# A change to a kernel

A Trainium2 kernel in raw Bass. Each change is traced through the code before it is run; then its result is given, and at the end why.

## The inputs

From the reference program:

~~~python
D_MODEL = 2048
BATCH = 1
SEQ = 256
DEPTH = 1
MEM_LEN = 256
EPS = 1e-6
NEG_INF = -1e30
ROPE_THETA = 500000.0
Q_BLOCK = 128
DA_HEADS = 8
DA_DK = 64
DA_DV = 2 * DA_DK
NSA_HEADS = 16
NSA_GROUPS = 4
NSA_HPG = NSA_HEADS // NSA_GROUPS
NSA_DK = 64
CMP_LEN = 32
CMP_STRIDE = 16
CMP_HIDDEN = 128
SEL_LEN = 64
SEL_TOPK = 16
WINDOW = 512
FORCE_BONUS = 100.0
ROPE_DIM = DA_DK // 4
X_HEADS = 4
X_DH = 128
PEER_HEADS = 8
PEER_NKEYS = 128
PEER_EXPERTS = PEER_NKEYS * PEER_NKEYS
PEER_DQ = 256
PEER_TOPK = 16
PEER_CHUNK = 128
SPLIT_SIZES = (DA_HEADS * 2 * DA_DK, DA_HEADS * 2 * DA_DK, DA_HEADS * DA_DV,
               NSA_HEADS * NSA_DK, 6 * NSA_GROUPS * NSA_DK, NSA_HEADS * 3, 2 * D_MODEL)
IN_COLS = sum(SPLIT_SIZES)
SPLIT_POINTS = [int(o) for o in np.cumsum(SPLIT_SIZES)[:-1]]
kernel_name = 'hybrid_diffattn_nsa_peer_block'
~~~

The reference program's inputs, by name, type and shape:

~~~text
x: float32 [1, 256, 2048]
mem: float32 [1, 256, 2048]
positions: int32 [1, 256]
norm_mix_g: float32 [1, 2048]
w_in: float32 [1, 2048, 9776]
da_lambda_q1: float32 [1, 64]
da_lambda_k1: float32 [1, 64]
da_lambda_q2: float32 [1, 64]
da_lambda_k2: float32 [1, 64]
da_subln_g: float32 [1, 128]
nsa_cmp_pos: float32 [1, 32, 64]
nsa_cmpk_w1: float32 [1, 2048, 128]
nsa_cmpk_w2: float32 [1, 128, 64]
nsa_cmpv_w1: float32 [1, 2048, 128]
nsa_cmpv_w2: float32 [1, 128, 64]
w_branch_da: float32 [1, 1024, 2048]
w_branch_nsa: float32 [1, 1024, 2048]
w_out: float32 [1, 2048, 2048]
norm_x_g: float32 [1, 2048]
norm_mem_g: float32 [1, 2048]
w_xq: float32 [1, 2048, 512]
w_xkv: float32 [1, 2048, 1024]
w_xo: float32 [1, 512, 2048]
norm_ffn_g: float32 [1, 2048]
peer_wq: float32 [1, 2048, 2048]
peer_keys1: float32 [1, 128, 128]
peer_keys2: float32 [1, 128, 128]
peer_u: float32 [1, 16384, 2048]
peer_v: float32 [1, 16384, 2048]
norm_final_g: float32 [2048]
~~~

## The kernel

This version passes the check below. Parts that the changes do not touch are left out, as marked.

~~~python
import math
from contextlib import ExitStack
import numpy as np
import concourse.bass as bass
from concourse import mybir
F32 = mybir.dt.float32
U32 = mybir.dt.uint32
I32 = mybir.dt.int32
F32R = mybir.dt.float32r
ALU = mybir.AluOpType
ACT = mybir.ActivationFunctionType
AX = mybir.AxisListType
P = 128
D = 2048
S = 256
C = S // P
KT = D // P
NW = 512
PIECES = 8
# ... lines 20 to 25 stand in the diff
N_H, N_G, N_DK = 16, 4, 64
ZQ, ZK, ZV, NQ, NKV = 0, 1024, 2048, 3072, 4096
QKV_COLS = NKV + 6 * N_G * N_DK
NG_COLS = N_H * 3
BG = QKV_COLS + NG_COLS
K_CMP, V_CMP, K_SEL, V_SEL, K_WIN, V_WIN = (NKV + 256 * n for n in range(6))
ATT_SCALE = DA_DK ** -0.5
# ... lines 33 to 41 left out
T_KV, T_QKV, T_NG, T_BG, T_BR, T_WO, T_XQ, T_XO, T_PQ = 0, 2, 13, 14, 22, 26, 30, 31, 32
N_TILES = 36
N_QKV, N_BG, N_BR, N_WO, N_PQ = 11, 8, 4, 4, 4
# ... lines 45 to 47 left out
G_OT, G_MIX, G_X2, G_QX, G_OX, G_X3, G_PQ = 64, 72, 80, 88, 90, 92, 100
# ... lines 49 to 53 left out
RES_KB = 157
# ... lines 55 to 60 left out
class Chain:
    def __init__(self, eng, sem):
        self.eng, self.sem, self.n, self.var, self.per = eng, sem, 0, None, 0
    def __call__(self, ins):
        self.n += 1
        ins.then_inc(self.sem, 1)
        self.eng.wait_ge(self.sem, self.n if self.var is None else self.var * self.per + self.n)
    def loop(self, var, per):
        self.var, self.per, self.first = var, per, self.n
    def end(self, trips):
        assert self.n - self.first == self.per, (self.n - self.first, self.per)
        self.n += self.per * (trips - 1)
        self.var = None
def block_program(nc, x, mem, positions, norm_mix_g, w_in, lq1, lk1, lq2, lk2, subln_g, cmp_pos, ck1, ck2,
# ... lines 75 to 77 left out
    with ctx:
        def sb(name, shape, dt=F32):
            return ctx.enter_context(nc.sbuf_tensor(name, shape, dt))
        def sem(name):
# ... lines 82 to 90 left out
        xr = at_kb("xr", 48, [P, 2, KT, S], F32R)
# ... lines 92 to 94 left out
        orr = at_kb("orr", RES_KB, [P, 2, KT, S], F32R)
# ... lines 96 to 105 left out
        stage_a = big[:, 1024:2048].rearrange("p (c n) -> p c n", c=C)
# ... lines 107 to 131 left out
        oxr = xr[:, :, 0:X_H, :]
# ... lines 133 to 136 left out
        vmem = sb("vmem", [P, C, NW])
# ... lines 138 to 148 left out
        vc = sb("vc", [N_CMP, N_G * N_DK])
        lamb = sb("lamb", [P, 8])
        subg = sb("subg", [P, DA_DV])
        pos_i = sb("pos_i", [P, C], I32)
        rope = sb("rope", [P, 6, C, ROPE_HALF])
        inv = sb("inv", [P, ROPE_HALF])
        ssq = sb("ssq", [P, 12])
# ... lines 156 to 162 stand in the diff
        rec = sb("rec", [P, 8])
        coef = sb("coef", [P, 4])
        tmp3 = sb("tmp3", [P, 3 * N_DK])
        cs = sb("cs", [P, C, 2, N_CMP])
        cmx = sb("cmx", [P, 4])
        csum = sb("csum", [P, 4])
        vmem_flat = vmem[:, :, :].rearrange("p c n -> p (c n)")
# ... lines 170 to 193 left out
        psum = ctx.enter_context(nc.psum_tensor("banks", [P, 8 * NW], F32))
        B = [psum[:, n * NW:(n + 1) * NW] for n in range(8)]
        vacc = psum[:, 4 * NW:8 * NW]
        mem_landed = [sem(f"mem_landed{c}") for c in range(C)]
        x_landed, small_landed, w1_landed, gmem_landed, gmix_landed, gx_landed, h_landed = map(sem, (
            "x_landed", "small_landed", "w1_landed", "gmem_landed", "gmix_landed", "gx_landed", "h_landed"))
        grow_landed, gfin_landed, out_landed = map(sem, ("grow_landed", "gfin_landed", "out_landed"))
        w_landed = [sem(f"w_landed{r}") for r in range(WR)]
        w_hi, w_split, w_used = sem("w_hi"), sem("w_split"), sem("w_used")
        hi_done = sem("hi_done")
        acc0_ready = sem("acc0_ready")
        nacc0_ready = sem("nacc0_ready")
        acc_free = [sem(f"acc_free{c}") for c in range(C)]
        nacc_free = [sem(f"nacc_free{c}") for c in range(C)]
        tp_ready = [sem(f"tp_ready{b}") for b in range(2)]
        tp_free = [sem(f"tp_free{b}") for b in range(2)]
        consts_ready, sq_done, ms_done, rstd_done, xn_done = map(sem, ("consts_ready", "sq_done", "ms_done", "rstd_done", "xn_done"))
        dve_steps, act_steps, pool_steps = map(sem, ("dve_steps", "act_steps", "pool_steps"))
        angle_ready, sin_done, ng_ready, gn_tanh, gn_done, rope_done = map(sem, ("angle_ready", "sin_done", "ng_ready", "gn_tanh", "gn_done", "rope_done"))
        lam_in, lam_exp = sem("lam_in"), sem("lam_exp")
        blk_ready, hid_ready, hid_done, cmp_ready, cmp_done = map(sem, ("blk_ready", "hid_ready", "hid_done", "cmp_ready", "cmp_done"))
        staged, sc_ready, sc_free, nm_ready, exp_done = map(sem, ("staged", "sc_ready", "sc_free", "nm_ready", "exp_done"))
# ... lines 216 to 222 stand in the diff
        v_landed = [sem(f"v_landed{r}") for r in range(RING)]
        dot_done, v_used, route_scores, route_exp, gelu_done, ga_ready, diag_ready, vacc_free, y_done = map(
            sem, ("dot_done", "v_used", "route_scores", "route_exp", "gelu_done", "ga_ready", "diag_ready", "vacc_free", "y_done"))
        x_v = x[0].rearrange("(c p) d -> p c d", p=P)
        mem_v = mem[0].rearrange("(c p) d -> p c d", p=P)
        out_v = out[0].rearrange("(c p) d -> p c d", p=P)
        N_SMALL = 12
        def pieces_of(m):
            return m.rearrange("(s k p) n -> s p k n", k=KS, p=P)
        block = ctx.enter_context(nc.Block())
        @block.sync
        def _(sp):
            for c in range(C):
                sp.dma_start(mn[:, c, :], mem_v[:, c, :]).then_inc(mem_landed[c], 16)
            sp.dma_start(gmem, norm_mem_g[0].partition_broadcast(P)).then_inc(gmem_landed, 16)
            def load(n, tile, src, cols=NW):
                sp.wait_ge(w_split, tile * PIECES + (n + 1))
                sp.dma_start(wraw[:, n % WR, :, 0:cols], src).then_inc(w_landed[n % WR], 16)
            kv, wi = pieces_of(w_xkv[0]), pieces_of(w_in[0])
            for t in range(2):
                for n in range(PIECES):
                    load(n, T_KV + t, kv[n][:, :, t * NW:(t + 1) * NW])
                    if t == 0 and n == WR - 1:
                        sp.dma_start(xn, x_v).then_inc(x_landed, 16)
                        sp.dma_start(gmix, norm_mix_g[0].partition_broadcast(P)).then_inc(gmix_landed, 16)
            with sp.Fori(0, N_QKV) as i:
                for n in range(PIECES):
                    load(n, i + T_QKV, wi[n][:, :, bass.ds(i * NW, NW)])
            for n in range(PIECES):
                load(n, T_NG, wi[n][:, :, QKV_COLS:BG], NG_COLS)
            for b in range(2):
                sp.wait_ge(tp_ready[b], (G_CMP - 2 + b) // 2 + 1)
            for t, m in enumerate((ck1, cv1)):
                sp.dma_start(w1[:, t, :, :], m[0].rearrange("(l d) h -> d l h", d=64)).then_inc(w1_landed, 16)
            with sp.Fori(0, N_BG) as i:
                for n in range(PIECES):
                    load(n, i + T_BG, wi[n][:, :, bass.ds(i * NW + BG, NW)])
            br = (pieces_of(w_bda[0]), pieces_of(w_bnsa[0]))
            with sp.Fori(0, N_BR) as i:
# ... lines 262 to 270 stand in the diff
                sp.wait_ge(tp_ready[b], (G_X2 - 2 + b) // 2 + 1)
            sp.dma_start(gx, norm_x_g[0].partition_broadcast(P)).then_inc(gx_landed, 16)
            sp.dma_start(grow, norm_ffn_g[0].partition_broadcast(P)).then_inc(grow_landed, 16)
            xq, xo = pieces_of(w_xq[0]), pieces_of(w_xo[0])
            for n in range(PIECES):
                load(n, T_XQ, xq[n])
            for n in range(PIECES):
                load(n, T_XO, xo[n % 2][:, :, n // 2 * NW:(n // 2 + 1) * NW])
            pq = pieces_of(peer_wq[0])
            with sp.Fori(0, N_PQ) as i:
                for n in range(PIECES):
                    load(n, i + T_PQ, pq[n][:, :, bass.ds(i * NW, NW)])
            sp.wait_ge(w_split, N_TILES * PIECES + WR)
            sp.dma_start(gfin[:, :], norm_final_g.partition_broadcast(P)).then_inc(gfin_landed, 16)
            for c in range(C):
                sp.wait_ge(y_done, c + 1)
                sp.dma_start(out_v[:, c, :], xn3[:, c, :]).then_inc(out_landed, 16)
            sp.wait_ge(out_landed, 16 * C)
        @block.gpsimd
        def _(pool):
            link = Chain(pool, pool_steps)
            link(nc.gpsimd.memset(ident[:, :], 0.0))
            nc.gpsimd.affine_select(out=ident[:, :], in_=ident[:, :], compare_op=ALU.not_equal, fill=1.0, base=0,
                                    pattern=[[-1, P]], channel_multiplier=1).then_inc(consts_ready, 1)
            nc.gpsimd.memset(nhalf[:, :], -0.5).then_inc(consts_ready, 1)
            link(nc.gpsimd.memset(causal[:, :], 0.0))
            nc.gpsimd.affine_select(out=causal[:, :], in_=causal[:, :], compare_op=ALU.is_ge, fill=NEG, base=P,
# ... lines 298 to 300 left out
            for m, fill in ((cm_add, NEG), (cm_mul, 0.0)):
                nc.gpsimd.affine_select(out=m[:, :, :], in_=m[:, :, :], compare_op=ALU.is_ge, fill=fill,
# ... lines 303 to 306 left out
            def rsqrt(n, cols=C):
                pool.wait_ge(ms_done, n + 1)
                nc.gpsimd.tensor_tensor(rstd[:, 2 * n:2 * n + cols], msq[:, 2 * n:2 * n + cols], nhalf[:, 0:cols],
                                        ALU.pow).then_inc(rstd_done, 1)
# ... lines 311 to 315 left out
            with pool.Fori(0, N_G) as g:
                for j in range(2):
                    last_q = (11, 14)[j]
                    pool.wait_ge(tp_ready[0], g * 5 + last_q - (1 if j else 0))
                    pool.sem_inc(pool_turns, 1)
                    nc.gpsimd.tensor_copy(dqk[:, :, 0, :], z[:, :, bass.ds(g * 256 + (ZQ + 128 * j), 128)])
                    nc.gpsimd.tensor_copy(dqk[:, :, 1, :], z[:, :, bass.ds(g * 256 + (ZK + 128 * j), 128)]).then_inc(staged, 1)
                    pool.wait_ge(tp_ready[1], g * 5 + last_q - (1 if j else 0))
                    pool.sem_inc(pool_turns, 1)
                    nc.gpsimd.tensor_copy(nqs[:, :, :], z[:, :, bass.ds(g * 256 + (NQ + 128 * j), 128)]).then_inc(staged, 1)
# ... lines 326 to 333 stand in the diff
                if has_v:
                    if not (isinstance(u, int) and u == 1):
                        pool.wait_ge(v_used, u * 16 + (RING - 32))
                        pool.sem_inc(pool_turns, 1)
                    nc.gpsimd.tensor_copy(idx_v[1 - par][:, :], idx_u[1 - par][:, :]).then_inc(idx_v_ready, 1)
                    pool.wait_ge(idx_v_ready, u)
                    pool.sem_inc(pool_turns, 1)
# ... lines 341 to 343 left out
                for j in range(PK):
                    r = j % RING
                    if has_u:
                        pool.wait_ge(dot_done, u * 16 + (j + 1))
                        pool.sem_inc(pool_turns, 1)
                        nc.gpsimd.indirect_dma_start(u_ring[:, r, :], None, peer_u[0],
                                                     bass.IndirectOffsetOnAxis(ap=idx_u[par][:, j:j + 1], axis=0)).then_inc(u_landed[r], 16)
                    if has_v:
                        pool.wait_ge(v_used, u * 16 + (j + 1 - 16))
                        pool.sem_inc(pool_turns, 1)
                        nc.gpsimd.indirect_dma_start(v_ring[:, r, :], None, peer_v[0],
                                                     bass.IndirectOffsetOnAxis(ap=idx_v[1 - par][:, j:j + 1], axis=0)).then_inc(v_landed[r], 16)
            step(0, True, False, 0)
            pool.wait_ge(w_used, N_TILES * PIECES + WR)
            step(1, True, True, 1)
            with pool.Fori(0, PH - 1) as i:
                step(0, True, True, i * 2 + 2)
                step(1, True, True, i * 2 + 3)
            step(0, False, True, UNITS)
# ... lines 363 to 365 left out
        def _(pe):
# ... lines 367 to 372 left out
            def evacuated(n, g=None):
                if g is None:
                    pe.wait_ge(tp_free[n % 2], n // 2 + 2)
                else:
                    pe.wait_ge(tp_free[n % 2], g * (ATT_GROUPS // 2) + (G_ATT // 2 + n // 2 + 2))
            def transposes(n, tiles, g=None):
                bank = tp_begin(n, g)
                pe.sem_inc(pe_turns, 1)
                for src, col in tiles:
                    p, m = src.shape
                    last = nc.tensor.transpose(bank[0:m, col:col + p], src, ident[0:p, 0:p])
                last.then_inc(tp_ready[n % 2], 1)
            def part(tile, acc, n, lhs, bank=0, first=0, final=PIECES - 1, cols=NW):
                pe.wait_ge(w_split, tile * PIECES + (n + 1 + WR))
                for c in range(C):
                    if n == first:
                        pe.wait_ge((acc_free if bank == 0 else nacc_free)[c], acc + 1)
                    for k in range(KS):
                        hi, lo = (lhs[:, t, (n - first) * KS + k, c * P:(c + 1) * P] for t in range(2))
                        w_h, w_l = (ws[:, n % WR, t, k, 0:cols] for t in range(2))
                        dst = B[bank + c][:, 0:cols]
                        nc.tensor.matmul(dst, hi, w_h, start=(n == first and k == 0), stop=False)
                        nc.tensor.matmul(dst, hi, w_l, start=False, stop=False)
                        last = nc.tensor.matmul(dst, lo, w_h, start=False, stop=(n == final and k == KS - 1))
                    if c == C - 1:
                        last.then_inc(w_used, 1)
                    elif n == final:
                        last.then_inc(acc0_ready if bank == 0 else nacc0_ready, 1)
# ... lines 401 to 460 left out
            def values(U, products):
                pe.wait_ge(at_ready, U + 2)
                pe.wait_ge(ev_done, U + 1)
# ... lines 464 to 468 left out
            with pe.Fori(0, N_G) as g:
                for j in range(2):
                    T1, T2, CS, TC = ((0, 1, 4, 5), (6, 7, 8, 9))[j]
                    step = g * 2 + j
                    U = [g * 12 + (6 * j + u) for u in range(6)]
                    def fill(n):
                        part(step + T_BG, step + T_BG, n, xr)
                    def S_(u):
                        c = u % 2
                        nk = (c + 1) * P
                        if u < 2:
                            score(U[u], u, c, [(dT[64 * m:64 * m + 64, 0, c * P:(c + 1) * P], dT[64 * m:64 * m + 64, 1, 0:nk]) for m in range(2)],
                                  step * 2 + (c + 1))
                        else:
                            score(U[u], u, c, [(nqT[:, u // 2 - 1, c * P:(c + 1) * P], kT[:, m, 0:nk]) for m in range(2)])
                    def TP(u):
                        c = u % 2
                        if u < 2:
                            probs_T(U[u], u, c + 1, da_ready, step * 2 + (c + 1))
                        else:
                            probs_T(U[u], u, 2 * (c + 1), exp_done, U[u] + 1 + LAG)
                    def PV(u):
                        c = u % 2
                        a = at[0][:, u % 2, :]
                        kcs = range(c + 1)
                        if u < 2:
                            values(U[u], [(B[7][:, 0:P], [(a[:, kc * P:(kc + 1) * P], z[:, kc, bass.ds(g * 256 + (ZV + 128 * j), 128)]) for kc in kcs])])
                        else:
                            if u == 2:
                                evacuated(TC, g)
                            values(U[u], [
                                (B[7][:, 0:64], [(pcT[:, u // 2 - 1, c * P:(c + 1) * P], vc[:, bass.ds(g * 64, 64)])]),
                                (B[7][:, 64:128], [(a[:, kc * P:(kc + 1) * P], z[:, kc, bass.ds(g * 64 + V_SEL, 64)]) for kc in kcs]),
                                (B[7][:, 128:192], [(a[:, (c + 1 + kc) * P:(c + 2 + kc) * P], z[:, kc, bass.ds(g * 64 + V_WIN, 64)]) for kc in kcs])])
# ... lines 503 to 510 left out
                    fill(0)
                    evacuated(T1, g)
                    S_(0), S_(1)
                    evacuated(T2, g)
                    if j == 0:
                        evacuated(2, g)
                        evacuated(3, g)
                    bank = tp_begin(CS, g)
                    pe.sem_inc(pe_turns, 1)
                    for c in range(C):
                        for t in range(2):
                            last = nc.tensor.matmul(bank[:, (2 * c + t) * N_CMP:(2 * c + t + 1) * N_CMP],
# ... lines 523 to 542 stand in the diff
                c, hf = n // 2, n % 2
# ... lines 544 to 569 stand in the diff
                evacuated(G_X2 + n)
            whole(T_XQ, xr)
            pe.wait_ge(act_steps, 6)
            for c in range(C):
                transposes(G_QX + c, [(stage_b[:, c, t * P:(t + 1) * P], t * P) for t in range(X_H)])
            for c in range(C):
                evacuated(G_QX + c)
                pe.wait_ge(nacc_free[c], 1 + N_BR)
# ... lines 578 to 588 left out
            for c in range(C):
                pe.wait_ge(ev_done, 48 + 2 * c + 2 + 1)
                transposes(G_OX + c, [(ox[:, c, t * P:(t + 1) * P], t * P) for t in range(X_H)])
            for c in range(C):
                evacuated(G_OX + c)
            for n in range(PIECES):
                part(T_XO, T_XO + n // 2, n, oxr, first=n // 2 * 2, final=n // 2 * 2 + 1)
            norm_groups(G_X3, xn3, 3)
            for n in range(8):
                evacuated(G_X3 + n)
            with pe.Fori(0, N_PQ) as i:
                whole(i + T_PQ, xr, i + A_PQ)
# ... lines 601 to 628 left out
        def _(act):
# ... lines 630 to 633 left out
            act.sem_inc(w_split, WR)
            act.sem_inc(w_used, WR)
# ... lines 636 to 646 left out
            def squares(n, c, src, junk):
# ... lines 648 to 650 left out
                A(junk, src, ACT.Square, accum_out=ssq[:, 2 * n + c:2 * n + c + 1]).then_inc(sq_done, 1)
            def hi(n, tile, cols=NW):
                q = n + AHEAD
                act.wait_ge(w_landed[q % WR], tile * (16 * PIECES // WR) + 16 * (q // WR + 1))
                act.wait_ge(w_used, tile * PIECES + (q + 1))
                A(ws[:, q % WR, 0, :, 0:cols], wraw[:, q % WR, :, 0:cols], ACT.Copy).then_inc(w_hi, 1)
# ... lines 657 to 677 left out
            def evac_acc(c, tile, acc, dst, signal):
                if c == 0:
                    act.wait_ge(acc0_ready, acc + 1)
                else:
                    act.wait_ge(w_used, tile * PIECES + (PIECES + WR))
# ... lines 683 to 729 left out
            def exps(U, u, nk, x=0):
                act.wait_ge(nm_ready, U + 1)
                act.wait_ge(pt_ready, U + 1)
                for m in range(2):
                    last = A(Pr[x][:, u % 2, m * nk:(m + 1) * nk], Sc[x][:, u % 2, m * nk:(m + 1) * nk], ACT.Exp,
                             bias=nmx[:, u % 2, m:m + 1], accum_out=sums[:, u, 1 + m:2 + m])
# ... lines 736 to 740 left out
            with act.Fori(0, N_G) as g:
                for j in range(2):
                    T1, T2, CS, TC = ((0, 1, 4, 5), (6, 7, 8, 9))[j]
                    step = g * 2 + j
# ... lines 745 to 753 left out
                    tile = step + T_BG
                    exps(U[0], 0, nks[0])
                    exps(U[1], 1, nks[1])
                    hi(0, tile)
                    act.wait_ge(cm_ready, step + 1)
                    A(cs[:, :, :, :].rearrange("p c t n -> p (c t n)"), cs[:, :, :, :].rearrange("p c t n -> p (c t n)"), ACT.Exp).then_inc(cexp_done, 1)
                    hi(1, tile)
                    copy_pt(U[0], 0, nt[0])
                    exps(U[2], 2, nks[2])
                    hi(2, tile)
                    copy_pt(U[1], 1, nt[1])
                    exps(U[3], 3, nks[3])
                    hi(3, tile)
# ... lines 767 to 769 left out
                    hi(4, tile)
                    copy_pt(U[3], 3, nt[3])
                    exps(U[5], 5, nks[5])
                    hi(5, tile)
                    copy_pt(U[4], 4, nt[4])
                    hi(6, tile)
                    copy_pt(U[5], 5, nt[5])
                    hi(7, tile)
                    for c in range(C):
                        evac_acc(c, step + T_BG, step + T_BG, None, None)
                        A(gates[:, c, bass.ds(g * 1024 + 512 * j, NW)], B[c], ACT.Tanh, scale=0.5).then_inc(acc_free[c], 1)
# ... lines 781 to 793 stand in the diff
            for c in range(C):
                squares(2, c, h[:, c, :], square_b)
            for c in range(C):
                for q in range(4):
                    evac_hi(G_X2 + 4 * c + q, H_X2 + 4 * c + q, xr[:, 0, 4 * q:4 * q + 4, c * P:(c + 1) * P])
            for n in range(PIECES):
                hi(n, T_XQ)
# ... lines 801 to 814 left out
            for n in range(PIECES):
                hi(n, T_XO)
            act.wait_ge(h_done, 2 * N_WO + 2 * X_H)
            for c in range(C):
                squares(3, c, h[:, c, :], square_b)
            for c in range(C):
                for q in range(4):
                    evac_hi(G_X3 + 4 * c + q, H_X3 + 4 * c + q, xr[:, 0, 4 * q:4 * q + 4, c * P:(c + 1) * P])
            def query_tile(i, pieces=PIECES):
                for n in range(pieces):
                    hi(n, i + T_PQ)
                for c in range(C):
                    if c == 0:
                        act.wait_ge(acc0_ready, i + (A_PQ + 1))
                    else:
                        act.wait_ge(w_used, i * PIECES + ((T_PQ + 1) * PIECES + WR))
# ... lines 831 to 836 left out
                for hh in range(2):
                    act.wait_ge(tp_ready[hh], i * 2 + (G_PQ // 2 + 2))
                    A(scores[:, bass.ds(i * 1024 + 512 * hh, 512)] if not isinstance(i, int) else scores[:, i * 1024 + 512 * hh:i * 1024 + 512 * hh + 512],
                      B[2 + hh], ACT.Copy).then_inc(tp_free[hh], 1)
            def route_softmax(u):
                act.wait_ge(route_scores, u + 1)
                A(ex[:, :], sc16[:, :], ACT.Exp, bias=nsc[:, :], accum_out=exs[:, 0:1]).then_inc(route_exp, 1)
# ... lines 844 to 875 left out
        def _(dve):
# ... lines 877 to 882 left out
            dve.sem_inc(ev_done, 1)
# ... lines 884 to 891 left out
            def mean_squares(n, cols=2, count=None):
                dve.wait_ge(sq_done, count)
                V.tensor_scalar(msq[:, 2 * n:2 * n + cols], ssq[:, 2 * n:2 * n + cols], 1.0 / D, EPS, ALU.mult, ALU.add).then_inc(ms_done, 1)
            def scale_rows(n, src, dst, gain):
                dve.wait_ge(rstd_done, n + 1)
                for c in range(C):
                    V.scalar_tensor_tensor(out=dst[:, c, :], in0=src[:, c, :], scalar=rstd[:, 2 * n + c:2 * n + c + 1], in1=gain,
                                           op0=ALU.mult, op1=ALU.mult).then_inc(xn_done, 1)
            def lo(n, tile, cols=NW):
                q = n + AHEAD
                dve.wait_ge(w_hi, tile * PIECES + (q + 1))
                V.tensor_tensor(ws[:, q % WR, 1, :, 0:cols], wraw[:, q % WR, :, 0:cols], ws[:, q % WR, 0, :, 0:cols].bitcast(F32),
                                ALU.subtract).then_inc(w_split, 1)
# ... lines 905 to 939 left out
            V.tensor_scalar(rope[:, 3, :, :], rope[:, 1, :, :], math.pi / 2, None, ALU.add).then_inc(angle_ready, 1)
            link(V.tensor_tensor(lamp[:, 0:64], lam4[:, 0, :], lam4[:, 1, :], ALU.mult))
            link(V.tensor_tensor(lamp[:, 64:128], lam4[:, 2, :], lam4[:, 3, :], ALU.mult))
            V.reduce_sum(lamb[:, 0:2], lamp.rearrange("p (t d) -> p t d", t=2), axis=AX.X).then_inc(lam_in, 1)
# ... lines 944 to 963 left out
            for tiles, parts in ((4, [(ZQ, 32)]), (8, [(NQ, 16)]), (11, [(K_CMP, 4), (K_SEL, 4), (K_WIN, 4)])):
# ... lines 965 to 976 left out
                for c in range(C):
                    for first, n in parts:
                        rotate(c, first, n)
# ... lines 980 to 983 left out
            V.tensor_scalar(gn[:, :, :], gn[:, :, :], 0.5, 0.5, ALU.mult, ALU.add).then_inc(gn_done, 1)
            dve.wait_ge(lam_exp, 1)
            link(V.tensor_tensor(lamb[:, 4:5], lamb[:, 3:4], lamb[:, 2:3], ALU.subtract))
            link(V.tensor_scalar(lamb[:, 5:6], lamb[:, 4:5], -LAMBDA_INIT, None, ALU.add))
            neg_lam = lamb[:, 5:6]
            for t in range(2):
                for c in range(C):
                    dve.wait_ge(tp_free[c], (G_CMP + 2 * t + c) // 2 + 2)
                for lh in range(2):
                    last = V.tensor_tensor(blk[:, t, 16 * lh:16 * lh + 16, :, :],
                                           xsT[:, t, :, 16 * lh:16 * lh + 240].rearrange("p g (n l) -> p l g n", l=16),
                                           posT[:, 16 * lh:16 * lh + 16].unsqueeze(2).unsqueeze(3).broadcast_to([64, 16, N_G, N_CMP]), ALU.add)
                last.then_inc(blk_ready, 1)
            def softmax_in(U, u, nk, mask, x=0):
# ... lines 998 to 1002 left out
                if mask is None:
                    V.tensor_scalar(sv, pv, X_SCALE, None, ALU.mult).then_inc(sc_free, 1)
                else:
                    V.scalar_tensor_tensor(out=sv, in0=pv, scalar=ATT_SCALE, in1=mask.unsqueeze(1).broadcast_to([P, 2, nk]),
                                           op0=ALU.mult, op1=ALU.add).then_inc(sc_free, 1)
                dve.wait_ge(sc_free, U + 1 + LAG)
                link(V.reduce_max(mx[:, b, :], sv, axis=AX.X))
                V.tensor_scalar(nmx[:, b, :], mx[:, b, :], -1.0, None, ALU.mult).then_inc(nm_ready, 1)
            with dve.Fori(0, N_G) as g:
                link.loop(g, ATT_STEPS)
                for j in range(2):
                    CS, TC = ((4, 5), (8, 9))[j]
                    step = g * 2 + j
                    U = [g * 12 + (6 * j + u) for u in range(6)]
                    def SM(u):
                        c = u % 2
                        softmax_in(U[u], u, (c + 1) * P, causal[:, P:2 * P] if c == 0 else causal[:, :])
                    def difference(u):
                        dve.wait_ge(exp_done, U[u] + 1 + LAG)
                        nk = (u + 1) * P
                        p0, p1 = Pr[0][:, u, 0:nk], Pr[0][:, u, nk:2 * nk]
                        link(V.reciprocal(rec[:, 0:2], sums[:, u, 1:3]))
                        V.tensor_scalar(coef[:, 0:1], rec[:, 1:2], neg_lam, None, ALU.mult)
                        link(V.tensor_scalar(p0, p0, rec[:, 0:1], None, ALU.mult))
                        V.scalar_tensor_tensor(out=p0, in0=p1, scalar=coef[:, 0:1], in1=p0, op0=ALU.mult, op1=ALU.add).then_inc(da_ready, 1)
                    def EV(u):
# ... lines 1029 to 1035 stand in the diff
                        link(V.reciprocal(rec[:, 2:5], sums[:, u, 0:3]))
                        link(V.tensor_tensor(coef[:, 1:4], rec[:, 2:5], gn[:, c, bass.ds(g * 12 + (6 * j + 3 * t), 3)], ALU.mult))
                        tv = tmp3[:, :].rearrange("p (b d) -> p b d", b=3)
                        link(V.tensor_tensor(tv, B[7][:, 0:3 * N_DK].rearrange("p (b d) -> p b d", b=3),
# ... lines 1040 to 1045 stand in the diff
                        for c in range(C):
                            last = V.scalar_tensor_tensor(out=cs[:, c, :, :], in0=B[2 + CS % 2][:, 30 * c:30 * c + 30].rearrange("p (t n) -> p t n", t=2),
                                                          scalar=ATT_SCALE, in1=cm_add[:, c, :].unsqueeze(1).broadcast_to([P, 2, N_CMP]),
                                                          op0=ALU.mult, op1=ALU.add)
                        last.then_inc(tp_free[CS % 2], 1)
                        dve.wait_ge(tp_free[CS % 2], g * 5 + (G_ATT // 2 + CS // 2 + 2))
                        flat = cs[:, :, :, :].rearrange("p c t n -> p (c t) n")
                        link(V.reduce_max(cmx[:, :], flat, axis=AX.X))
                        V.tensor_tensor(flat, flat, cmx[:, :].unsqueeze(2).broadcast_to([P, 4, N_CMP]), ALU.subtract).then_inc(cm_ready, 1)
                    def compressed_out():
                        dve.wait_ge(cexp_done, step + 1)
                        flat = cs[:, :, :, :].rearrange("p c t n -> p (c t) n")
                        link(V.reduce_sum(csum[:, :], flat, axis=AX.X))
                        for c in range(C):
                            last = V.tensor_tensor(cs[:, c, :, :], cs[:, c, :, :], cm_mul[:, c, :].unsqueeze(1).broadcast_to([P, 2, N_CMP]), ALU.mult)
                        last.then_inc(cp_ready, 1)
# ... lines 1062 to 1086 stand in the diff
                        dve.wait_ge(acc0_ready, i + (T_BR + 1))
                    else:
                        dve.wait_ge(w_used, i * PIECES + (T_BR * PIECES + 4 + WR))
                    dve.wait_ge(tp_ready[c], i + G_MIX // 2)
                    V.scalar_tensor_tensor(out=stage_a[:, c, :], in0=gates[:, c, bass.ds(i * NW, NW)], scalar=1.0, in1=B[c],
                                           op0=ALU.add, op1=ALU.mult).then_inc(acc_free[c], 1)
                    lo(4 + c, i + T_BR)
                for n in range(6, PIECES):
                    lo(n, i + T_BR)
                for c in range(C):
                    if c == 0:
                        dve.wait_ge(nacc0_ready, i + 1)
                    else:
                        dve.wait_ge(w_used, i * PIECES + ((T_BR + 1) * PIECES + WR))
                        dve.wait_ge(mix_ready, i * 2 + 1)
                    V.scalar_tensor_tensor(out=half_mix, in0=gates[:, c, bass.ds(i * NW + D, NW)], scalar=1.0, in1=B[4 + c],
                                           op0=ALU.add, op1=ALU.mult).then_inc(nacc_free[c], 1)
# ... lines 1104 to 1117 stand in the diff
                    else:
                        dve.wait_ge(w_used, i * PIECES + ((T_WO + 1) * PIECES + WR))
                    hv = h[:, c, bass.ds(i * NW, NW)]
# ... lines 1121 to 1126 stand in the diff
            norm_lo(G_X2, H_X2, xr)
            for n in range(PIECES):
                lo(n, T_XQ)
            def XEV(v):
                c, hp = v // 2, v % 2
                dve.wait_ge(pv_ready, 48 + v + 1 + LAG)
                link(V.reciprocal(rec[:, 0:2], sums[:, v, 1:3]))
                V.tensor_tensor(ox[:, c, 256 * hp:256 * hp + 256].rearrange("p (m d) -> p m d", m=2), B[7][:, 0:256].rearrange("p (m d) -> p m d", m=2),
                                rec[:, 0:2].unsqueeze(2).broadcast_to([P, 2, P]), ALU.mult).then_inc(ev_done, 1)
# ... lines 1136 to 1142 left out
            for n in range(X_H):
                lo(2 * n, T_XO)
                lo(2 * n + 1, T_XO)
                for c in range(C):
                    if c == 0:
                        dve.wait_ge(acc0_ready, T_XO + n + 1)
                    else:
                        dve.wait_ge(w_used, T_XO * PIECES + 2 * n + 2 + WR)
                    hv = h[:, c, n * NW:(n + 1) * NW]
                    V.tensor_tensor(hv, B[c], hv, ALU.add).then_inc(acc_free[c], 1)
                    dve.wait_ge(acc_free[c], T_XO + n + 2)
                    dve.sem_inc(h_done, 1)
# ... lines 1155 to 1157 left out
            norm_lo(G_X3, H_X3, xr)
            for n in range(PIECES):
                lo(n, T_PQ)
# ... lines 1161 to 1170 left out
            def route(u, src, par):
# ... lines 1172 to 1175 left out
                link(V.tensor_tensor(cand[:, :, :], top[:, 0, :].unsqueeze(2).broadcast_to([P, PK, PK]),
# ... lines 1177 to 1180 left out
                V.tensor_scalar(nsc[:, :], sc16[:, 0:1], -1.0, None, ALU.mult).then_inc(route_scores, 1)
# ... lines 1182 to 1195 left out
                V.scalar_tensor_tensor(out=idx_u[par][:, :], in0=e12[:, 0, :], scalar=float(NKEYS), in1=e12[:, 1, :],
                                       op0=ALU.mult, op1=ALU.add).then_inc(idx_ready, 1)
# ... lines 1198 to 1201 left out
            def dot(u, par, j):
# ... lines 1203 to 1205 left out
                V.scalar_tensor_tensor(out=product, in0=u_ring[:, r, :], scalar=1.0, in1=xn3[:, par, :], op0=ALU.mult, op1=ALU.mult,
                                       accum_out=dots[:, par, j:j + 1]).then_inc(dot_done, 1)
            def weigh(u, par):
                dve.wait_ge(gelu_done, u + 1)
                V.tensor_tensor(ga[:, par, :], act_u[:, :], gw[:, par, :], ALU.mult).then_inc(ga_ready, 1)
            def add_out(u, par):
                dve.wait_ge(v_used, u * 16 + (16 + RING))
                V.tensor_tensor(h[:, par, :], vacc, h[:, par, :], ALU.add).then_inc(vacc_free, 1)
# ... lines 1214 to 1229 left out
            def step(u, par, add, route_next):
# ... lines 1231 to 1265 left out
            for c in range(C):
# ... lines 1267 to 1270 left out
                V.scalar_tensor_tensor(out=xn3[:, c, :], in0=h[:, c, :], scalar=rstd[:, 2 * n:2 * n + 1], in1=gfin[:, :],
                                       op0=ALU.mult, op1=ALU.mult).then_inc(y_done, 1)
# ... lines 1273 to 1291 left out
~~~

## The check

Each version is built for the chip and then run in the instruction-level simulator with its race detector on. The run must end, and the outputs must be finite and agree with the reference within bounds. A version can fail by a data race, a semaphore race, a deadlock, NaN or inf, wrong values, a read of memory that it has not written, or a refusal by the build. The simulator fills memory that was never written with NaN and refuses most reads of bytes that still belong to an earlier tile.

## Change 1, to the kernel above

~~~diff
--- before.py
+++ after.py
@@ -20,6 +20,7 @@
 KS = KT // PIECES
 WR = 4
 AHEAD = 3
+MIX_AFTER = 2
 EPS = 1e-6
 NEG = -1e30
 DA_H, DA_DK, DA_DV = 8, 64, 128
@@ -156,7 +157,7 @@
         msq = sb("msq", [P, 12])
         rstd = sb("rstd", [P, 12])
         nhalf = sb("nhalf", [P, 16])
-        ms16 = sb("ms16", [P, 3, 16])
+        ms2 = sb("ms2", [P, 3, 2])
         mx = sb("mx", [P, 2, 2])
         nmx = sb("nmx", [P, 2, 2])
         sums = sb("sums", [P, 6, 4])
@@ -216,7 +217,7 @@
         da_ready, pt_ready, at_ready, pv_ready, ev_done = map(sem, ("da_ready", "pt_ready", "at_ready", "pv_ready", "ev_done"))
         map0_done = sem("map0_done")
         cm_ready, cexp_done, cp_ready = map(sem, ("cm_ready", "cexp_done", "cp_ready"))
-        subln_ms, subln_rstd, subln_done, mix_ready, h_done = map(sem, ("subln_ms", "subln_rstd", "subln_done", "mix_ready", "h_done"))
+        subln_sq, subln_ms, subln_rstd, subln_done, mix_ready, h_done = map(sem, ("subln_sq", "subln_ms", "subln_rstd", "subln_done", "mix_ready", "h_done"))
         idx_ready, idx_v_ready = map(sem, ("idx_ready", "idx_v_ready"))
         pool_turns, pe_turns, dve_turns = map(sem, ("pool_turns", "pe_turns", "dve_turns"))
         u_landed = [sem(f"u_landed{r}") for r in range(RING)]
@@ -262,9 +263,13 @@
                 for n in range(PIECES):
                     load(n, i + T_BR, br[n // 4][n % 4][:, :, bass.ds(i * NW, NW)])
             wo = pieces_of(w_out[0])
+            for n in range(WR):
+                load(n, T_WO, wo[n][:, :, 0:NW])
             sp.wait_ge(w_used, T_WO * PIECES + WR)
             sp.dma_start(h[:, :, :], x_v).then_inc(h_landed, 16)
-            with sp.Fori(0, N_WO) as i:
+            for n in range(WR, PIECES):
+                load(n, T_WO, wo[n][:, :, 0:NW])
+            with sp.Fori(1, N_WO - 1) as i:
                 for n in range(PIECES):
                     load(n, i + T_WO, wo[n][:, :, bass.ds(i * NW, NW)])
             for b in range(2):
@@ -326,8 +331,8 @@
                     if j == 0:
                         nc.gpsimd.tensor_copy(kks[:, 0, :, :], z[:, :, bass.ds(g * 64 + K_SEL, 64)])
                         nc.gpsimd.tensor_copy(kks[:, 1, :, :], z[:, :, bass.ds(g * 64 + K_WIN, 64)]).then_inc(staged, 1)
-            pool.wait_ge(subln_ms, 1)
-            nc.gpsimd.tensor_tensor(ms16[:, 2, :], ms16[:, 1, :], nhalf[:, :], ALU.pow).then_inc(subln_rstd, 1)
+                    pool.wait_ge(subln_ms, g * 2 + j + 1)
+                    nc.gpsimd.tensor_tensor(ms2[:, 2, :], ms2[:, 1, :], nhalf[:, 0:C], ALU.pow).then_inc(subln_rstd, 1)
             rsqrt(2)
             rsqrt(3)
             def step(par, has_u, has_v, u):
@@ -523,20 +528,22 @@
                                                     nqT[:, t, c * P:(c + 1) * P], kcT[:, bass.ds(g * N_CMP, N_CMP)],
                                                     start=True, stop=True)
                     last.then_inc(tp_ready[CS % 2], 1)
-                    fill(1), fill(2)
+                    fill(1)
                     TP(0), S_(2)
+                    fill(2)
+                    PV(0), TP(1), S_(3)
                     fill(3)
-                    PV(0), TP(1), S_(3)
-                    fill(4)
                     PV(1), TP(2), S_(4)
                     pe.wait_ge(cp_ready, step + 1)
                     transposes(TC, [(cs[:, c, t, :], (2 * t + c) * P) for t in range(2) for c in range(C)], g)
+                    fill(4)
+                    PV(2), TP(3), S_(5)
                     fill(5)
-                    PV(2), TP(3), S_(5)
+                    PV(3), TP(4)
                     fill(6)
-                    PV(3), TP(4)
+                    PV(4), TP(5)
                     fill(7)
-                    PV(4), TP(5), PV(5)
+                    PV(5)
             pe.wait_ge(ev_done, 48 + 1)
             pe.wait_ge(sc_free, 48 + LAG)
             for n in range(4):
@@ -544,26 +551,38 @@
                 transposes(G_OT + n, [(z[:, c, NQ + (4 * hf + t) * P:NQ + (4 * hf + t + 1) * P], t * P) for t in range(4)])
             for n in range(4):
                 c, hf = n // 2, n % 2
-                if hf == 0:
-                    pe.wait_ge(subln_done, c + 1)
+                if n == 0:
+                    pe.wait_ge(subln_done, C * DA_H)
                 transposes(G_OT + 4 + n, [(z[:, c, ZQ + (4 * hf + t) * P:ZQ + (4 * hf + t + 1) * P], t * P) for t in range(4)])
             for n in range(8):
                 evacuated(G_OT + n)
-            with pe.Fori(0, N_BR) as i:
-                for n in range(PIECES):
-                    if n < 4:
-                        part(i + T_BR, i + T_BR, n, orr[:, :, 0:8, :], final=3)
-                    else:
-                        part(i + T_BR, i, n, orr[:, :, 8:16, :], bank=4, first=4)
+            def branch_part(i, n):
+                if n < 4:
+                    part(i + T_BR, i + T_BR, n, orr[:, :, 0:8, :], final=3)
+                else:
+                    part(i + T_BR, i, n, orr[:, :, 8:16, :], bank=4, first=4)
+            def mix_transposes(i):
                 for c in range(C):
                     pe.wait_ge(mix_ready, i * 2 + (c + 1))
                     pe.wait_ge(tp_free[c], i + (G_MIX // 2 + 1))
                     for t in range(4):
                         last = nc.tensor.transpose(B[2 + c][:, t * P:(t + 1) * P], stage_a[:, c, t * P:(t + 1) * P], ident[:, :])
                     last.then_inc(tp_ready[c], 1)
-            for n in range(2):
-                evacuated(G_X2 - 2 + n)
-            with pe.Fori(0, N_WO) as i:
+            for n in range(PIECES):
+                branch_part(0, n)
+            with pe.Fori(1, N_BR - 1) as i:
+                for n in range(PIECES):
+                    if n == MIX_AFTER:
+                        mix_transposes(i - 1)
+                    branch_part(i, n)
+            for n in range(PIECES):
+                if n == MIX_AFTER:
+                    mix_transposes(N_BR - 1)
+                if n == PIECES - KS:
+                    for b in range(2):
+                        evacuated(G_X2 - 2 + b)
+                part(T_WO, T_WO, n, xr)
+            with pe.Fori(1, N_WO - 1) as i:
                 whole(i + T_WO, xr)
             norm_groups(G_X2, xn2, 2)
             for n in range(8):
@@ -781,13 +800,22 @@
             for n in range(8):
                 c, hf, first = (n % 4) // 2, n % 2, 8 if n < 4 else 0
                 evac_hi(G_OT + n, H_OT + n, orr[:, 0, first + 4 * hf:first + 4 * hf + 4, c * P:(c + 1) * P])
-            with act.Fori(0, N_BR) as i:
-                for n in range(PIECES):
-                    hi(n, i + T_BR)
+            def mix_hi(i):
                 for c in range(C):
                     act.wait_ge(tp_ready[c], i + (G_MIX // 2 + 1))
                     A(xr[:, 0, bass.ds(i * 4, 4), c * P:(c + 1) * P], four(c), ACT.Copy).then_inc(hi_done, 1)
-            with act.Fori(0, N_WO) as i:
+            for n in range(PIECES):
+                hi(n, T_BR)
+            with act.Fori(1, N_BR - 1) as i:
+                for n in range(PIECES):
+                    if n == MIX_AFTER:
+                        mix_hi(i - 1)
+                    hi(n, i + T_BR)
+            for n in range(PIECES):
+                if n == MIX_AFTER:
+                    mix_hi(N_BR - 1)
+                hi(n, T_WO)
+            with act.Fori(1, N_WO - 1) as i:
                 for n in range(PIECES):
                     hi(n, i + T_WO)
             act.wait_ge(h_done, 2 * N_WO)
@@ -1029,7 +1057,14 @@
                         c = u % 2
                         dve.wait_ge(pv_ready, U[u] + 1 + LAG)
                         if u < 2:
-                            V.tensor_copy(z[:, c, bass.ds(g * 256 + (ZQ + 128 * j), 128)], B[7][:, 0:P]).then_inc(ev_done, 1)
+                            out_u = z[:, c, bass.ds(g * 256 + (ZQ + 128 * j), 128)]
+                            V.tensor_copy(out_u, B[7][:, 0:P]).then_inc(ev_done, 1)
+                            dve.wait_ge(ev_done, U[u] + 2)
+                            V.scalar_tensor_tensor(out=tmp3[:, 0:P], in0=out_u, scalar=1.0, in1=out_u, op0=ALU.mult, op1=ALU.mult,
+                                                   accum_out=ms2[:, 0, c:c + 1]).then_inc(subln_sq, 1)
+                            if c == 1:
+                                dve.wait_ge(subln_sq, step * 2 + 2)
+                                V.tensor_scalar(ms2[:, 1, :], ms2[:, 0, :], 1.0 / DA_DV, EPS, ALU.mult, ALU.add).then_inc(subln_ms, 1)
                             return
                         t = u // 2 - 1
                         link(V.tensor_copy(sums[:, u, 0:1], csum[:, 2 * c + t:2 * c + t + 1]))
@@ -1040,6 +1075,12 @@
                                              coef[:, 1:4].unsqueeze(2).broadcast_to([P, 3, N_DK]), ALU.mult))
                         V.reduce_sum(z[:, c, bass.ds(g * 256 + (NQ + 128 * j + 64 * t), 64)],
                                      tmp3[:, :].rearrange("p (b d) -> p d b", b=3), axis=AX.X).then_inc(ev_done, 1)
+                    def head_norm():
+                        dve.wait_ge(subln_rstd, step + 1)
+                        for c in range(C):
+                            out_u = z[:, c, bass.ds(g * 256 + (ZQ + 128 * j), 128)]
+                            V.scalar_tensor_tensor(out=out_u, in0=out_u, scalar=ms2[:, 2, c:c + 1], in1=subg[:, :],
+                                                   op0=ALU.mult, op1=ALU.mult).then_inc(subln_done, 1)
                     def compressed_in():
                         dve.wait_ge(tp_ready[CS % 2], g * 5 + (G_ATT // 2 + CS // 2 + 1))
                         dve.wait_ge(tp_ready[1], g * 5 + (12, 15)[j])
@@ -1062,25 +1103,16 @@
                     tile = step + T_BG
                     SM(0), SM(1), difference(0), lo(0, tile), compressed_in(), difference(1), lo(1, tile)
                     compressed_out(), SM(2), lo(2, tile), EV(0), SM(3), lo(3, tile), EV(1), SM(4), lo(4, tile), EV(2)
-                    SM(5), lo(5, tile), EV(3), lo(6, tile), EV(4), lo(7, tile), EV(5)
+                    SM(5), lo(5, tile), EV(3), head_norm(), lo(6, tile), EV(4), lo(7, tile), EV(5)
                 link.end(N_G)
-            dve.wait_ge(ev_done, 48 + 1)
-            sq = stage_a.rearrange("p c n -> p (c n)")
-            for c in range(C):
-                link(V.tensor_tensor(sq, z[:, c, 0:1024], z[:, c, 0:1024], ALU.mult))
-                link(V.reduce_sum(ms16[:, 0, 8 * c:8 * c + 8], sq.rearrange("p (h d) -> p h d", h=DA_H), axis=AX.X))
-            V.tensor_scalar(ms16[:, 1, :], ms16[:, 0, :], 1.0 / DA_DV, EPS, ALU.mult, ALU.add).then_inc(subln_ms, 1)
-            dve.wait_ge(subln_rstd, 1)
-            for c in range(C):
-                o = z[:, c, 0:1024].rearrange("p (h d) -> p h d", h=DA_H)
-                link(V.tensor_tensor(o, o, ms16[:, 2, 8 * c:8 * c + 8].unsqueeze(2).broadcast_to([P, DA_H, DA_DV]), ALU.mult))
-                V.tensor_tensor(o, o, subg[:, :].unsqueeze(1).broadcast_to([P, DA_H, DA_DV]), ALU.mult).then_inc(subln_done, 1)
             for n in range(8):
                 c, hf, first = (n % 4) // 2, n % 2, 8 if n < 4 else 0
                 evac_lo(G_OT + n, H_OT + n, [orr[:, t, first + 4 * hf:first + 4 * hf + 4, c * P:(c + 1) * P] for t in range(2)])
-            with dve.Fori(0, N_BR) as i:
+            def branch_tile(i):
                 for c in range(C):
                     for n in range(2 * c, 2 * c + 2):
+                        if n == MIX_AFTER and not isinstance(i, int):
+                            mix_lo(i - 1)
                         lo(n, i + T_BR)
                 for c in range(C):
                     if c == 0:
@@ -1104,14 +1136,12 @@
                     dve.wait_ge(nacc_free[c], i + 2)
                     dve.wait_ge(acc_free[c], i + (T_BR + 2))
                     V.tensor_tensor(stage_a[:, c, :], stage_a[:, c, :], half_mix, ALU.add).then_inc(mix_ready, 1)
+            def mix_lo(i):
                 for c in range(C):
                     dve.wait_ge(hi_done, i * 2 + (H_MIX + c + 1))
                     V.tensor_tensor(xr[:, 1, bass.ds(i * 4, 4), c * P:(c + 1) * P], B[2 + c].rearrange("p (t s) -> p t s", t=4),
                                     xr[:, 0, bass.ds(i * 4, 4), c * P:(c + 1) * P].bitcast(F32), ALU.subtract).then_inc(tp_free[c], 1)
-            dve.wait_ge(h_landed, 16)
-            with dve.Fori(0, N_WO) as i:
-                for n in range(PIECES):
-                    lo(n, i + T_WO)
+            def residual(i):
                 for c in range(C):
                     if c == 0:
                         dve.wait_ge(acc0_ready, i + (T_WO + 1))
@@ -1121,6 +1151,19 @@
                     V.scalar_tensor_tensor(out=hv, in0=B[c], scalar=0.5, in1=hv, op0=ALU.mult, op1=ALU.add).then_inc(acc_free[c], 1)
                     dve.wait_ge(acc_free[c], i + (T_WO + 2))
                     dve.sem_inc(h_done, 1)
+            branch_tile(0)
+            with dve.Fori(1, N_BR - 1) as i:
+                branch_tile(i)
+            for n in range(PIECES):
+                if n == MIX_AFTER:
+                    mix_lo(N_BR - 1)
+                lo(n, T_WO)
+            dve.wait_ge(h_landed, 16)
+            residual(0)
+            with dve.Fori(1, N_WO - 1) as i:
+                for n in range(PIECES):
+                    lo(n, i + T_WO)
+                residual(i)
             mean_squares(2, count=6)
             dve.wait_ge(gx_landed, 16)
             scale_rows(2, h, xn2, gx)
~~~

### Trace

1. Hunks in order.
- Constant `MIX_AFTER = 2`.
- `ms16 [P,3,16]` becomes `ms2 [P,3,2]`; semaphore `subln_sq` added.
- SP: T_WO tile 0 peeled, its first four loads before the `h` DMA, then `Fori(1, N_WO - 1)`.
- Pool: subln power moved into the head loop, on `ms2`.
- PE attention: `fill` calls moved among S_/TP/PV.
- PE tail: waits `subln_done` 16; branch tile 0 peeled; `mix_transposes(i-1)` inside the next tile; last mix inside T_WO tile 0.
- ACT: `mix_hi` deferred alike.
- DVE: squares in `EV(0)`, `EV(1)`; `head_norm` after `EV(3)`; old subln block removed; `branch_tile`, `mix_lo`, `residual`.

2. SP loads. `load(n, T_WO)` waits w_split >= 208+n+1; w_split starts at 4, so n=3 needs 208 real splits, all of the BR pieces. DVE's `lo(4..7)` of the last BR tile split T_WO pieces 0..., wait counts: `lo(n)` splits piece n+3, so piece 207 is split by `lo(4, 25)`. Loading WO piece 0 needs 205 splits, piece 203 plus one, no use of the `h` wait. The `h` DMA keeps w_used >= 212, 208 real pieces, as before. Piece 4 of T_WO comes after it and is first needed by `hi(1, T_WO)`. The PE reaches 208 uses from BR work only. No cycle.

3. Is `h` newly exposed? Its DMA condition is unchanged, and in both versions the last mix transposes were outside that condition. The new overlap is more T_WO parts reading `xr` and `ws`; the addresses of `h` are left out, but before the change the last mix writes to `xr` were also unordered with this DMA. DVE reads `h` after `wait_ge(h_landed, 16)`, which precedes `residual(0)`.

4. Head squares, g=0, j=0. `ev_done` starts at 1. EV(0) raises it to 2, and the wait is U+2 = 2. EV(1): U=1, 3. At g=3, j=1, u=1: U=43, wait 45, 44 evacuations plus 1. So `out_u` has landed before the square reads it. `accum_out` goes to `ms2[:,0,c]`, and `subln_sq >= step*2+2` is met only by both squares. The sum runs over P=128=DA_DV columns, matching `1.0 / DA_DV`.

5. `tmp3` as junk: EV(0) and EV(1) write 128 of 192 columns. EV(5)'s reduce reads it earlier, EV(2) writes it later. Between each pair come `link` waits in SM (reduce_max) on later DVE instructions; DVE is strict FIFO, so the earlier accesses are finished.

6. `ms2` between engines. Pool waits subln_ms >= step+1, writes row 2; DVE waits subln_rstd >= step+1. Row 1 of step s+1 is written after `head_norm` of s saw Pool's completion. Row 2 of s+1 waits for subln_ms s+2, attached to a DVE instruction after `head_norm` of s, with links between. Both directions close. Operands are SBUF, fp32, legal on Pool; `nhalf[:, 0:C]` is [P,2], like `rsqrt`.

7. Does Pool now hold up staging? Attention groups start at 24, so tp_ready[0] is 12+5g at entry. Staging for j=1 waited 13+5g, after group T1=0. It must now also follow EV(1) of j=0, hence PV(1). T1 of j=1 is group 6, behind TC=5 on the PE, and TC stands after PV(1). So even an early T1 cannot precede PV(1). The lines with those transposes (503-510) are left out; the group numbers settle the order. The Pool wait has no `pool_turns` increment, unlike the other loop waits; the Trainium skill gives no requirement for one, and `pool_turns` has no visible waiter.

8. `head_norm` writes z columns ZQ+128*step. Later staging reads the columns of later steps. Two increments times 8 steps gives 16 = `C * DA_H`, which PE awaits. `subg` is read in the loop; its preparation is left out, the `lam4` inputs being consumed earlier. The loop adds no `link`, so ATT_STEPS holds; the six removed links lie outside the loop and `Chain` counts itself.

9. Fills. `hi(n)` needs fill(n-1) used; fill(n) needs lo(n-3). PE: fill1, TP0/S2, fill2, PV0/TP1/S3, fill3, PV1/TP2/S4, TC, fill4, PV2/TP3/S5, fill5, PV3/TP4, fill6, PV4/TP5, fill7, PV5. ACT: hi2 after exps2 needs fill1; hi3 after exps3 needs fill2; hi4 needs fill3; hi5 after exps5 needs fill4; hi6 after copy_pt4 needs fill5; hi7 after copy_pt5 needs fill6. Each fill precedes the S or TP that feeds ACT's preceding item. DVE: fill4 needs lo1, fill5 lo2, fill6 lo3 (after SM3, S3), fill7 lo4 (after EV1, SM4). The order among S, TP, TC and PV is unchanged. No cycle; the fills use B0 and B1 only.

10. Branch pipeline, tile i=1. PE does parts 0 and 1, then mix_ready >= 1, 2 (set at the end of branch_tile(0)) and tp_free >= 37, the initial 1+36. ACT: hi(0), hi(1) need used pieces up to piece 0 of the tile, then tp_ready >= 37. DVE: lo(0), lo(1), then mix_lo(0) awaits hi_done H_MIX+1, +2. Everything is produced. Stage reuse: branch_tile(1) waits tp_ready[c] >= 37, transposes of mix 0 complete. B2/B3 go PE to ACT to DVE to PE by tp_ready, hi_done, tp_free.

11. T_WO tile 0 reads `xr`, two k tiles per piece. Pieces 0,1 need mix 0: mix_transposes(2) earlier awaited tp_free 39, so mix 0 and 1 are written. At n=2, mix_transposes(3) awaits 40, mix 2 done, covering pieces 2..5 (k 4..11). At n=6, `evacuated(78)`, `(79)` await 41, mix 3 done, covering k 12..15. DVE awaited hi_done first, so ACT's half is ordered too. ACT and DVE put mix 3 at n=2, which needs only parts 0 and 1; the pieces those use were split earlier.

12. Loop bounds. `Fori(1, N_BR - 1)` gives i=1,2,3 if the second argument is a trip count, 1,2 if it is a stop. Old printed loops start at 0 and cannot tell them apart. Under a stop reading, tile 25 is never done and `mix_ready >= 7` in `mix_transposes(3)` hangs. All engines write N-1 for N-1 remaining trips, which fits a count. The definition is not printed, so this stays an open risk.

13. Static values inside `bass.ds`, such as `bass.ds(i * 4, 4)` with i=3 and `bass.ds(i * NW, NW)` with i=0, are new; `query_tile` avoids an integer there. The ranges are in bounds (12..15 of 16). Expressions `(i - 1) * 2` stay nonnegative.

14. Weighing. No ordering fault follows from the printed lines. The riskiest new access is the T_WO read of `xr` while mix 3 is in progress; `evacuated(G_X2 - 2 + b)` at n=6 closes it. What remains are the builder's loop arguments, where a stop reading would give a hang. A pass is the forecast.

Verdict before the run: it passes the check (chance of passing: 79 in 100).

### Result

The version deadlocked.

~~~text
DeadlockException: Deadlock detected!
simulate(): machine quiescent with 17 timeline(s) still parked — deadlock:
  core 0 I-3136: parked on SemWait { wait: SyncWait { sync_type: semaphore, id: 117, ant_name: Some("w_split"), wait_mode: sem_ge_imm, wait_value: Some(213), wait_reg: None }, receive_overhead_ns: 12 }
  core 0 I-327: parked on SemWait { wait: SyncWait { sync_type: semaphore, id: 117, ant_name: Some("w_split"), wait_mode: sem_ge_reg, wait_value: None, wait_reg: Some("SP_tmp_324") }, receive_overhead_ns: 0 }
  core 0 I-4857: parked on SemWait { wait: SyncWait { sync_type: semaphore, id: 115, ant_name: Some("w_landed3"), wait_mode: sem_ge_imm, wait_value: Some(848), wait_reg: None }, receive_overhead_ns: 4 }
  core 0 I-660: parked on SemWait { wait: SyncWait { sync_type: semaphore, id: 132, ant_name: Some("ms_done"), wait_mode: sem_ge_imm, wait_value: Some(3), wait_reg: None }, receive_overhead_ns: 35 }
  core 0 I-6699: parked on SemWait { wait: SyncWait { sync_type: semaphore, id: 116, ant_name: Some("w_hi"), wait_mode: sem_ge_imm, wait_value: Some(212), wait_reg: None }, receive_overhead_ns: 7 }
[cut]
~~~

## Trying a fix

Step 12's stop reading holds. Tile 25 is skipped, so `w_split` stays at 207: PE wants 213, the SP register wait likely 208, ACT `w_landed3` 848 and DVE `w_hi` 212 for `T_WO`. The seven `Fori(1, N - 1)` loops need stop N.

~~~diff
--- before.py
+++ after.py
@@ -270,5 +270,5 @@
             for n in range(WR, PIECES):
                 load(n, T_WO, wo[n][:, :, 0:NW])
-            with sp.Fori(1, N_WO - 1) as i:
+            with sp.Fori(1, N_WO) as i:
                 for n in range(PIECES):
                     load(n, i + T_WO, wo[n][:, :, bass.ds(i * NW, NW)])
@@ -571,5 +571,5 @@
             for n in range(PIECES):
                 branch_part(0, n)
-            with pe.Fori(1, N_BR - 1) as i:
+            with pe.Fori(1, N_BR) as i:
                 for n in range(PIECES):
                     if n == MIX_AFTER:
@@ -583,5 +583,5 @@
                         evacuated(G_X2 - 2 + b)
                 part(T_WO, T_WO, n, xr)
-            with pe.Fori(1, N_WO - 1) as i:
+            with pe.Fori(1, N_WO) as i:
                 whole(i + T_WO, xr)
             norm_groups(G_X2, xn2, 2)
@@ -807,5 +807,5 @@
             for n in range(PIECES):
                 hi(n, T_BR)
-            with act.Fori(1, N_BR - 1) as i:
+            with act.Fori(1, N_BR) as i:
                 for n in range(PIECES):
                     if n == MIX_AFTER:
@@ -816,5 +816,5 @@
                     mix_hi(N_BR - 1)
                 hi(n, T_WO)
-            with act.Fori(1, N_WO - 1) as i:
+            with act.Fori(1, N_WO) as i:
                 for n in range(PIECES):
                     hi(n, i + T_WO)
@@ -1153,5 +1153,5 @@
                     dve.sem_inc(h_done, 1)
             branch_tile(0)
-            with dve.Fori(1, N_BR - 1) as i:
+            with dve.Fori(1, N_BR) as i:
                 branch_tile(i)
             for n in range(PIECES):
@@ -1161,5 +1161,5 @@
             dve.wait_ge(h_landed, 16)
             residual(0)
-            with dve.Fori(1, N_WO - 1) as i:
+            with dve.Fori(1, N_WO) as i:
                 for n in range(PIECES):
                     lo(n, i + T_WO)
~~~

With stops `N_BR` and `N_WO` the loops cover i = 1, 2, 3, so tiles 25 and 29 run and every absolute count matches the work before it. The stopped run had already reached the `T_WO` code after all heads, which speaks for the attention part. Still untried are the use of mix 3 inside `T_WO` tile 0 and the order around the `h` DMA; their counts close on paper. Chance of passing: 90 in 100.

The patched version passed the check.

The run confirms the cause in the simulator (the patched version was not run on a chip): with stops `N_BR` and `N_WO`, PE, ACT and DVE take every branch tile and all four engines take every output tile. The patch cures the fault. It adds no waits and gives up no overlap or part of the change. All printed loops with the slip were changed together; no run tested the branch and output loops apart.

## Why change 1 failed

The second argument of `Fori` is a stop, as the two runs decide. Before the change every branch and output loop began at 0, where stop and trip count are the same number, so the four engines agreed on the tiles. A chip would hang as well: no engine can supply the missing increments, and the Trainium skill's "Debugging Trainium Hangs" names unsatisfiable semaphore waits as a cause.

The trace in hindsight. Step 12 asked the right question and then dismissed it: "All engines write N-1 for N-1 remaining trips, which fits a count." That took the author's consistency as evidence. It also passed over SP's branch loop, which was not peeled and remained `Fori(0, N_BR)`, so SP's code asks for four branch tiles under either reading. The step itself derived a hang under the stop reading, so the forecast of a pass rested on an unsupported count reading.

Step 12 also named the wrong stopping point. PE does not reach `mix_ready >= 7` in `mix_transposes(3)`, because part 0 of T_WO waits for `w_split` first. The slip in the `N_WO` loops, which step 12 did not follow up, would have hung a version with only the branch loops mended. SP would end its output loads with piece 231, and ACT's `hi(5, 28)` needs piece 232. DVE would then stop in `lo(5, 28)`, before `residual(2)`, and `h_done` would stay at 4 of the 8 that `2 * N_WO` asks (not run).

Step 11 relied on `mix_transposes(2)` having run in the loop. Under the real bounds i = 3 never happens in the failing version, so its chain holds only for the patched version.

Step 13's doubt about integers inside `bass.ds` is settled for the build and simulator: the patched version keeps `bass.ds(i * 4, 4)` with an integer i and passes.

Step 2's "`lo(4..7)` of the last BR tile split T_WO pieces 0..." is off by one, since `lo(4, 25)` splits piece 207 and T_WO piece 0 comes with `lo(5, 25)`. Its "The PE reaches 208 uses from BR work only" also fails under the real bounds, where tiles 0 to 24 give 200 uses.

To carry over. When a first iteration is peeled off a `Fori(0, N)` loop, establish whether the second argument is a stop or a count, since loops from 0 cannot show it. Then count each engine's tiles against the absolute tile number in the next semaphore wait, including the loading engine whose loop was left alone.
